# A change to a kernel

A Trainium2 kernel in raw Bass. Each change is traced through the code before it is run; then its result is given, and at the end why.

## The inputs

From the reference program:

~~~python
D_MODEL = 1024
BATCH = 1
SEQ = 512
DEPTH = 2
CHUNK = 64
REC_CHUNK = 16
Q_BLOCK = 128
N_MEM = 256
EPS = 1e-6
MASK_VALUE = -1e30
LB_FLOOR = 1e-30
MLA_HEADS = 4
MLA_Q_LORA = 256
MLA_KV_LORA = 256
MLA_NOPE = 128
MLA_ROPE = 64
MLA_V = 128
MLA_QK = MLA_NOPE + MLA_ROPE
ROPE_THETA = 10000.0
GLA_HEADS = 4
GLA_DK = 32
GLA_DV = 64
GLA_GATE_RANK = 16
GLA_TAU = 16.0
HGRN_HEADS = 4
HGRN_DK = 64
HGRN_DV = 64
D_MIX = MLA_HEADS * MLA_V + GLA_HEADS * GLA_DV + HGRN_HEADS * HGRN_DV
IN_SIZES = (
    MLA_Q_LORA, MLA_KV_LORA, MLA_ROPE,
    GLA_HEADS * GLA_DK, GLA_HEADS * GLA_DK, GLA_HEADS * GLA_DV,
    GLA_GATE_RANK, GLA_HEADS * GLA_DV,
    HGRN_HEADS * HGRN_DK, HGRN_HEADS * HGRN_DK,
    HGRN_HEADS * HGRN_DV, HGRN_HEADS * HGRN_DV,
)
P_IN = sum(IN_SIZES)
CA_HEADS = 4
CA_HEAD_DIM = 128
D_FF = 2816
CONV_WIDTH = 3
kernel_name = 'hybrid_mla_gla_hgrn2_memory_convglu'
~~~

The reference program's inputs, by name, type and shape:

~~~text
x: float32 [1, 512, 1024]
mem: float32 [1, 256, 1024]
positions: int32 [1, 512]
norm_mix: float32 [2, 1024]
w_in: float32 [2, 1024, 2384]
mla_q_lat_norm: float32 [2, 256]
w_q_up: float32 [2, 256, 768]
mla_kv_lat_norm: float32 [2, 256]
w_kv_up: float32 [2, 256, 1024]
mla_q_norm: float32 [2, 192]
mla_k_norm: float32 [2, 192]
gla_w_gate: float32 [2, 16, 128]
gla_b_gate: float32 [2, 128]
gla_out_norm: float32 [2, 64]
hgrn_lb_logits: float32 [2, 256]
hgrn_out_norm: float32 [2, 64]
w_mix_out: float32 [2, 1024, 1024]
norm_ca: float32 [2, 1024]
norm_mem: float32 [2, 1024]
w_ca_q: float32 [2, 1024, 512]
w_ca_kv: float32 [2, 1024, 1024]
ca_q_norm: float32 [2, 128]
ca_k_norm: float32 [2, 128]
w_ca_out: float32 [2, 512, 1024]
norm_ffn: float32 [2, 1024]
w_ffn_in: float32 [2, 1024, 5632]
ffn_conv_w: float32 [2, 3, 2816]
ffn_conv_b: float32 [2, 2816]
w_ffn_out: float32 [2, 2816, 1024]
~~~

## The kernel

This version passes the check below. Parts that the changes do not touch are left out, as marked.

~~~python
def build_trunk(nc, A, out):
    import concourse.bass as bass
    from concourse import mybir
    from contextlib import ExitStack
    import math
    import numpy as np
    f32, f32r, bf16 = mybir.dt.float32, mybir.dt.float32r, mybir.dt.bfloat16
    i32, u8 = mybir.dt.int32, mybir.dt.uint8
    ACT, ALU, AX = mybir.ActivationFunctionType, mybir.AluOpType, mybir.AxisListType
    P = 128
    DEPTH, D, P_IN = A["w_in"].shape
    SEQ = A["x"].shape[1]
    NM = A["mem"].shape[1]
    NT, KD, MT = SEQ // P, D // P, NM // P
    QL, KVL = A["w_q_up"].shape[1], A["w_kv_up"].shape[1]
    NH = 4
    NOPE = VD = P
    QK = A["w_q_up"].shape[2] // NH
    ROPE = QK - NOPE
# ... lines 20 to 25 left out
    EPS, MASKED, TAU, THETA, LB_FLOOR, BLOCK = 1e-6, -1e30, 16.0, 10000.0, 1e-30, 64
# ... lines 27 to 48 left out
    spread_of, at = {}, 0
    for name, n in (("mla_q_norm", QK), ("mla_k_norm", QK), ("gla_out_norm", GDV), ("hgrn_out_norm", HDV)):
        spread_of[name] = (at, n)
# ... lines 52 to 106 left out
    def half_of(name, w, nk_all, half, k0=0):
# ... lines 108 to 110 left out
    for half in range(2):
# ... lines 112 to 126 left out
    for half in range(2):
# ... lines 128 to 132 left out
    LG = (8, 8, 6)
    assert sum(LG) == FC and NT == 4 and D == 2 * HALF
    LG_FIRST = tuple(sum(LG[:g]) for g in range(len(LG)))
    PRODUCTS = (("a11", "b11"), ("a12", "b21"), ("s2", "t2"), ("s1", "t1"), ("s3", "t3"), ("s4", "b22"), ("a22", "t4"))
    A_AT = {"a11": 0, "a12": 1, "a22": 2, "s1": 3, "s2": 4, "s3": 5, "s4": 6}
# ... lines 138 to 144 left out
        k0, two, half = LG_FIRST[g] + 4 * s, int(name[1]) - 1, column_half(layer, int(name[2]) - 1)
# ... lines 146 to 157 left out
    RAW, SPLIT, SLAB = 3, 3, 1024
# ... lines 159 to 176 left out
        before = sum(len(T_AT) * len(pair_slabs(j)) for j in range(g))
        return past(layer, "t_done") + before + T_AT[name] * len(pair_slabs(g)) + s + 1
    with ExitStack() as ctx:
# ... lines 180 to 185 left out
        ident = sb("ident", [P, P])
        ones = sb("ones", [P, P])
        pair_eye = sb("pair_eye", [P, P])
        LEVELS = (2, 4, 8, 16, 32, 64)
# ... lines 190 to 202 left out
        small = sb("small", [P, 636])
        KB = 1024
        ARENA = 157 * KB
        arena = sb("arena", [P, ARENA // 4])
        base = nc.sbuf_base - ARENA
        def place(name, kb, shape, dt=f32):
            size = 4 * int(np.prod(shape[1:]))
            assert int(kb * KB) + size <= ARENA, name
            return nc.alloc_sbuf_tensor_at(name, shape, dt, offset=base + int(kb * KB))
        x_hi = place("x_hi", 0, [P, KD, SEQ], f32r)
        x_lo = place("x_lo", 16, [P, KD, SEQ], f32r)
        R0, R1, R2, R3, R4, R5, R6 = 32, 48, 72, 80, 104, 125, 141
# ... lines 215 to 218 left out
        x_tok = place("x_tok", R3, [P, NT, D])
        h_sq = place("h_sq", R4, [P, KD, SEQ])
# ... lines 221 to 232 stand in the diff
        q_sq = place("q_sq", R1, [P, NT, NH * QK])
        k_sq = place("k_sq", R0 + 8, [P, NT, NH * NOPE])
        ya_hi, ya_lo = place("ya_hi", R3 + 4, [P, NH, SEQ], f32r), place("ya_lo", R3 + 12, [P, NH, SEQ], f32r)
        yb_hi, yb_lo = place("yb_hi", R1 + 8, [P, NH, SEQ], f32r), place("yb_lo", R1 + 16, [P, NH, SEQ], f32r)
        Qx = [[place(f"Qx{x}_{i}", kb, [P, NH, SEQ]) for i, kb in enumerate((16 * x, 16 * x + 8))] for x in range(2)]
        qk = place("qk", R3 + 14, [P, 3, SEQ])
        decay_x = place("decay_x", R3 + 20, [P, 3, SEQ // 2])
        o_tok = place("o_tok", R1, [P, NT, 512])
        k_hat = place("k_hat", R1 + 8, [P, 3, NT, P])
# ... lines 242 to 287 left out
        pb = [ctx.enter_context(nc.psum_tensor(f"bank{i}", [P, 512], f32)) for i in range(8)]
# ... lines 289 to 300 left out
        S = {n: ctx.enter_context(nc.semaphore(n)) for n in names}
# ... lines 302 to 316 left out
        def chain(eng, sem):
            count = [0]
            def link(ins):
                count[0] += 1
                ins.then_inc(sem, 1)
                eng.wait_ge(sem, count[0])
# ... lines 323 to 328 stand in the diff
        R_CK, R_CQ = 186, 210
        R_QK, R_O, R_KR = 260, 420, 548
        DIAG = 516
        FLIGHT = 3
        def pv_after(base):
# ... lines 334 to 340 stand in the diff
        SWEEP_UNITS = (2, 4, 3, 3, 2, 4)
# ... lines 342 to 347 left out
            return decay_x[rows_, f, SEQ // 2 - 2 * n:SEQ // 2 - n]
# ... lines 349 to 366 stand in the diff
        def past(layer, name):
            return layer * PER_LAYER[name]
# ... lines 369 to 375 left out
        with nc.Block() as block:
            arrivals, total = {}, [0] * RAW
            @block.sync
            def _(sp):
# ... lines 380 to 392 left out
                def out_weights(layer, g, name, s, nk):
                    if s:
                        pass
                    elif g:
                        last_use = {"b12": 4, "b22": 5, "b11": 6, "b21": 6}[name]
                        sp.wait_ge(S["out_lo"], out_los[slab_of(layer, ("out", g - 1, last_use, pair_slabs(g - 1)[-1][0]))])
                    elif name == "b21" and layer == LAST:
                        sp.wait_ge(S["hk_evac"], 2 * NT)
# ... lines 401 to 407 stand in the diff
                for layer in range(DEPTH):
                    for i, (nk, cols, src) in enumerate(slabs):
# ... lines 410 to 413 left out
                        if i == slab_at["q_up", 0]:
                            sp.dma_start(w_gate[ROPE:ROPE_LR, :], A["gla_w_gate"][layer]).then_inc(S["spread_in"], 16)
                            for name, (c, n) in spread_of.items():
# ... lines 417 to 423 stand in the diff
                            for m in range(MT):
                                sp.dma_start(mem_tok[:, m, :], A["mem"][0, m * P:(m + 1) * P, :]).then_inc(S["mem_in"], 16)
# ... lines 426 to 469 left out
                pool.tensor_tensor(even[0], odd[1], even[2], ALU.mult).then_inc(S["pair_prod"], 1)
# ... lines 471 to 510 left out
            def _(pool):
# ... lines 512 to 537 left out
                for layer in range(DEPTH):
                    for i, (nk, cols, src) in enumerate(slabs):
# ... lines 540 to 554 left out
                        pool.tensor_tensor(w_lo[gi % SPLIT][:, c0:n], whole[:, c0:n],
# ... lines 556 to 564 stand in the diff
                            for z, name in enumerate(("mla_q_norm", "mla_k_norm")):
                                g1, g2 = (spread_col(name)[:, x:x + ROPE // 2].unsqueeze(1).to_broadcast([P, NT, ROPE // 2])
                                          for x in (NOPE, NOPE + ROPE // 2))
                                for j, (g_, table) in enumerate(((g1, cos), (g2, sin), (g2, cos), (g1, sin))):
                                    pool.tensor_tensor(rot_tab[:, 4 * z + j], table[:, :, :], g_, ALU.mult
                                                       ).then_inc(S["tab_done"], 1)
# ... lines 571 to 589 left out
            def _(pe):
# ... lines 591 to 599 left out
                for layer in range(DEPTH):
                    def mark(ins, sem):
                        ins.then_inc(sem, 1)
                        count[id(sem)] = count.get(id(sem), 0) + 1
                        return sem, count[id(sem)]
                    def claim(b):
                        if b in freed:
                            pe.wait_ge(*freed[b])
# ... lines 608 to 714 left out
                    def token_group(names, bs, cols, x, k0, ready, done, evac, nt=NT, before={}, x2=None, k2=None, opened=False, turned=False, skip=0):
                        nk_all = sum(flat[slab_of(layer, n)][0] for n in names)
                        k = 0
                        for i, n in enumerate(names):
# ... lines 719 to 721 left out
                            for kk in range(flat[slab_of(layer, n)][0]):
# ... lines 723 to 728 left out
                                for t in range(nt):
# ... lines 730 to 735 left out
                                    if k == nk_all - 1:
                                        last = mark(mm, done)
                                k += 1
# ... lines 739 to 744 stand in the diff
                        items = NH * n_groups
                        for i in steps or range(items + pv_after(base)):
                            if i < items:
                                hd, b = i // n_groups, score_banks[i % len(score_banks)]
                                claim(b)
                                c = 0
                                for t in groups[i % n_groups]:
                                    n = n_keys(t)
                                    mm = score(pb[b][:, c:c + n], hd, t, n)
                                    c += n
                                mark(mm, S["score_mm"])
                                freed[b] = (S["score_exp"], past(layer, "score_exp") + base + i + 1)
                            j = i - FLIGHT
                            if 0 <= j < items:
                                b = turn_banks[j % len(turn_banks)]
                                claim(b)
                                pe.wait_ge(S["probs_done"], past(layer, "probs_done") + base + j + 1)
                                for c in range(0, sum(n_keys(t) for t in groups[j % n_groups]), P):
                                    mm = pe.transpose(pb[b][:, c:c + P], pr[j % FLIGHT][:, c:c + P], ident[:, :])
                                mark(mm, S["probsT_mm"])
                                freed[b] = (S["probsT_evac"], past(layer, "probsT_evac") + base + j + 1)
                            j = i - pv_after(base)
                            if 0 <= j < items and j % n_groups == n_groups - 1:
                                hd = j // n_groups
                                b = pv_banks[hd % len(pv_banks)]
                                claim(b)
                                pe.wait_ge(S["probsT_evac"], past(layer, "probsT_evac") + base + j + 1)
                                n_blocks = n_keys(NT - 1) // P
                                for n in range(n_blocks):
                                    q0 = q_from(n)
# ... lines 775 to 781 stand in the diff
                    def lat_evac(n):
# ... lines 783 to 864 left out
                    def diagonals(pair):
                        claim(3)
                        if pair:
                            pe.wait_ge(S["pair_prod"], past(layer, "pair_prod") + 1)
                        else:
                            pe.wait_ge(S["qk_prod"], past(layer, "qk_prod") + 1)
                        for n in range(NT):
                            for f in range(3):
                                c, hs = (8 * n, slice(0, NH)) if f == 0 else (8 * n + NH + 2 * (f - 1), slice(NH, NH + 2))
                                for half in HALVES:
                                    mm = pe.matmul(pb[3][half, c:c + hs.stop - hs.start], qk[:, f, n * P + half.start:n * P + half.stop],
                                                   head_of[:, hs], start=True, stop=True)
# ... lines 877 to 888 stand in the diff
                        m = LEVELS[li]
                        pe.wait_ge(S["qx_done"], past(layer, "qx_done") + 2 * li + x + 1)
                        pe.wait_ge(S["k_level"], past(layer, "k_level") + 2 * li + x + 1)
                        for n in range(NT):
# ... lines 893 to 904 left out
                            if n % 2:
                                mark(mm, S["sweep_mm"])
                                freed[b] = (S["swept"], past(layer, "swept") + 4 * li + b + 1)
                            if n == 1:
# ... lines 909 to 920 stand in the diff
# ... lines 921 to 925 left out
# ... lines 926 to 932 stand in the diff
                            if k % 2 and c == NT - 1 and (whole or half):
                                released[slab_of(layer, ("mix", 0, k // 2))] = mark(mm, S["slab_used"])
# ... lines 935 to 1002 left out
                    def project(name, nk, ready, x, base, half, k0=0, before={}, x2=None, k2=None, turned=True, skip=0):
                        token_group([(name, half, n) for n in range((nk + 1) // 2)], PROJ_BANKS[base // H_ADDS][half], HALF, x, k0, ready,
                                    S["proj_mm"], (S["h_added"], past(layer, "h_added") + base + NT * half), before=before, x2=x2, k2=k2, opened=skip > 0, turned=turned, skip=skip)
# ... lines 1006 to 1048 left out
                    def first_head_out(i):
# ... lines 1050 to 1056 stand in the diff
                                    (x_hi[:, NH, :], x_lo[:, NH, :]), True, False)
                    def steps(*some):
# ... lines 1059 to 1061 left out
                        attend(MLA_ITEMS, CA_BANKS, CA_GROUPS, ca_score, lambda t: NM, lambda n: 0,
# ... lines 1063 to 1069 stand in the diff
                        banks, opens, _, _ = OUT_OF[q]
                        o = A_AT[a]
                        for s, nk in pair_slabs(g):
                            wh, wl = use(("out", g, q, s))
                            for j in range(nk):
                                pair = 2 * s + j
                                pe.wait_ge(S["p_lo_done"], past(layer, "p_lo_done") + 3 * (LG_FIRST[g] // 2 + pair) + {0: 1, 1: 2, 2: 2}.get(o, 3))
# ... lines 1077 to 1111 left out
            def _(act_):
# ... lines 1113 to 1129 left out
                for layer in range(DEPTH):
# ... lines 1131 to 1173 left out
                        inverse_rms(small[:, r_col + 8:r_col + 12], small[:, r_col + 4:r_col + 8], pb[6][:, 0:NT], D, S["r_done"])
# ... lines 1175 to 1180 stand in the diff
                        items = NH * n_groups
                        def exponentials(i):
                            hd, c = i // n_groups, 0
                            act_.wait_ge(S["score_max"], past(layer, "score_max") + base + i + 1)
                            if i >= FLIGHT:
                                act_.wait_ge(S["probsT_mm"], past(layer, "probsT_mm") + base + i - FLIGHT + 1)
                            for t in groups[i % n_groups]:
                                n, st = n_keys(t), ATT + base // MLA_ITEMS * NH * NT + hd * NT + t
                                ex = act_.activation(pr[i % FLIGHT][:, c:c + n], pb[score_banks[i % len(score_banks)]][:, c:c + n], ACT.Exp,
                                                     bias=small[:, st + 32:st + 33], scale=scale(hd, t),
                                                     accum_out=small[:, st + 64:st + 65])
                                c += n
                            ex.then_inc(S["score_exp"], 1)
                        def turned(j):
# ... lines 1195 to 1201 stand in the diff
                                                     pb[turn_banks[j % len(turn_banks)]][:, c:c + nb * P].rearrange("p (n q) -> p n q", n=nb), ACT.Copy)
                                c += nb * P
                            ev.then_inc(S["probsT_evac"], 1)
                        for i in range(items + pv_after(base)):
                            if i < items and not turns_first:
                                exponentials(i)
                            if 0 <= i - FLIGHT < items:
                                turned(i - FLIGHT)
                            if i < items and turns_first:
                                exponentials(i)
# ... lines 1212 to 1218 stand in the diff
                        f, r0, dk = (0, GDK * hd, GDK) if x == 0 else (1 + hd // 2, HDK * (hd % 2), HDK)
                        r = slice(r0, r0 + dk)
                        dst, src = (odd_blocks(a, LEVELS[li]) for a in (Qx[x][li % 2][r, hd:hd + 1, :], Q[r, f:f + 1, :]))
                        ex = act_.activation(dst, src, ACT.Copy)
                        if hd == NH - 1:
                            ex.then_inc(S["qx_done"], 1)
# ... lines 1225 to 1317 left out
                    act_.activation(decay[:, 0, :], decay[:, 0, :], ACT.Exp, scale=1.0 / TAU).then_inc(S["gate_done"], 1)
                    def qkT(z, ts):
                        dn, dr = ((qT_n, qT_r), (kT_n, kT_r))[z]
                        for t in ts:
                            b = 2 * (t % 2)
                            act_.wait_ge(S["qkT_mm"], past(layer, "qkT_mm") + 2 * (z * NT + t) + 1)
                            act_.activation(dn[:, :, t * P:(t + 1) * P], pb[b][:, :].rearrange("p (h q) -> p h q", h=NH),
# ... lines 1325 to 1337 stand in the diff
                    link(act_.activation(K[:, 1:3, :], decay[:, 1:3, :], ACT.Sigmoid, scale=-1.0))
# ... lines 1339 to 1353 left out
                    def recurrent_values(ts):
                        for t in ts:
                            act_.wait_ge(S["tok_mm"], past(layer, "tok_mm") + NT + t + 1)
                            act_.activation(ci_tok[:, t, :], pb[4 + t][:, 0:256], ACT.Copy, scale=r_mix(t))
                            act_.activation(sg_tok[:, t, 256:512], pb[4 + t][:, 256:512], ACT.Copy, scale=r_mix(t)).then_inc(S["tok_evac"], 1)
# ... lines 1359 to 1366 stand in the diff
                        if i == 2:
                            ahead(("cig", 1))
                        if i == 7:
                            ahead(("cig", 2))
# ... lines 1371 to 1390 stand in the diff
                                    expand(li + 1, x, hd)
                        if li == len(LEVELS) - 2:
# ... lines 1393 to 1395 left out
                    for f in range(3):
                        act_.wait_ge(S["khat_t"], past(layer, "khat_t") + f + 1)
# ... lines 1398 to 1519 left out
            def _(dve):
# ... lines 1521 to 1564 left out
                for layer in range(DEPTH):
                    def low_half(w, name, k):
                        dve.wait_ge(S["x_hi_done"], past(layer, "x_hi_done") + w * KD + k + 1)
                        dve.scalar_tensor_tensor(x_lo[:, k, :], h[:, k, :], gain_of(layer + w // 3, name, k), x_hi[:, k, :].bitcast(f32),
                                                 ALU.mult, ALU.subtract).then_inc(S["x_lo_done"], 1)
                    def h_squares(w, half):
                        dve.wait_ge(S["h_sq_done"], past(layer, "h_sq_done") + (w - 1) * KD + (half + 1) * NT)
                        c = half * NT
                        link(dve.tensor_tensor(h_sq[:, c:c + 2, :], h_sq[:, c:c + 2, :], h_sq[:, c + 2:c + 4, :], ALU.add))
# ... lines 1574 to 1579 stand in the diff
                        items = NH * n_groups
                        lo_after = pv_after(base) + (0 if causal else 1)
                        for i in range(items + lo_after):
                            if i < items:
                                g_ = groups[i % n_groups]
                                bank, c = pb[score_banks[i % len(score_banks)]], 0
# ... lines 1586 to 1605 left out
                            if 0 <= j < items:
# ... lines 1607 to 1610 left out
                                for k, t in enumerate(g_):
                                    n = n_keys(t)
                                    last = dve.tensor_scalar(pr[j % FLIGHT][:, c:c + n], pr[j % FLIGHT][:, c:c + n],
                                                             small[:, st + 96 + k:st + 97 + k], None, ALU.mult)
                                    c += n
                                last.then_inc(S["probs_done"], 1)
# ... lines 1617 to 1623 stand in the diff
                            between(i)
                    def add_to_h(base, half, between=lambda c: None):
                        if base == 0 and layer == 0:
                            dve.wait_ge(S["h_in"], KD)
                        for c in range(NT):
                            k = half * NT + c
                            dve.wait_ge(S["proj_mm"], past(layer, "proj_mm") + base + k + 1)
# ... lines 1631 to 1854 left out
                    def next_queries(x, m):
                        f = slice(1, 3) if x else slice(0, 1)
                        if m == 0:
                            ins = dve.tensor_tensor(Q[:, f, :], Q[:, f, :], decay[:, f, :], ALU.mult)
                        else:
                            q = odd_blocks(Q[:, f, :], m)
                            d = block_decay(m, slice(0, P), f).rearrange("p f (b two) -> p f b two", two=2)[:, :, :, 0:1]
                            ins = dve.tensor_tensor(q, q, d.to_broadcast([P, 1 + x, SEQ // (2 * m), m]), ALU.mult)
# ... lines 1863 to 1877 left out
                    def first_queries(i):
# ... lines 1879 to 1883 left out
                        if i == 7:
                            dve.wait_ge(S["pair_prod"], past(layer, "pair_prod") + 1)
                        if i in (7, 8):
                            next_queries(i - 7, 1)
                        if i == FIRST_SWEEP:
# ... lines 1889 to 1895 stand in the diff
                    for li in range(1, len(LEVELS)):
# ... lines 1897 to 1911 left out
                            dve.tensor_tensor(new, new, own, ALU.mult).then_inc(S["state_done"], 1)
                        else:
                            dve.tensor_tensor(new, u[:, :].rearrange("p (h x) -> p h x", x=64), own, ALU.mult).then_inc(S["state_done"], 1)
# ... lines 1915 to 2020 left out
~~~

## The check

Each version is built for the chip and then run in the instruction-level simulator with its race detector on. The run must end, and the outputs must be finite and agree with the reference within bounds. A version can fail by a data race, a semaphore race, a deadlock, NaN or inf, wrong values, a read of memory that it has not written, or a refusal by the build. The simulator fills memory that was never written with NaN and refuses most reads of bytes that still belong to an earlier tile.

## Change 1, to the kernel above

~~~diff
--- before.py
+++ after.py
@@ -221,12 +221,12 @@
         h_tok = place("h_tok", R4 + 17, [P, NT, D])
         lat_hi = place("lat_hi", R0, [P, 4, SEQ], f32r)
         lat_lo = place("lat_lo", R0 + 8, [P, 4, SEQ], f32r)
-        probsT = place("probsT", R0, [P, NT, SEQ])
+        probsT = [place(f"probsT{i}", R0 + 2 * i, [P, SEQ]) for i in range(4)]
         probs = [place(f"probs{i}", R0 + 8 + 2 * i, [P, SEQ]) for i in range(3)]
         lat = place("lat", R1, [P, 4, SEQ])
         lat_sq = place("lat_sq", R1 + 8, [P, 4, SEQ])
         qT_n, kT_n = place("qT_n", R1, [P, NH, SEQ]), place("kT_n", R1 + 8, [P, NH, SEQ])
-        qT_r = place("qT_r", R1 + 16, [P, NH, SEQ])
+        qT_r = place("qT_r", R1 + 16, [P, 2, SEQ])
         kT_r = place("kT_r", R3, [P, 2, SEQ])
         v_tok = place("v_tok", R2, [P, NT, NH * VD])
         q_tok, k_tok = place("q_tok", R3, [P, NT, NH * QK]), place("k_tok", R3 + 12, [P, NT, NH * QK])
@@ -323,6 +323,13 @@
             return link
         MLA_GROUPS, CA_GROUPS = ((0, 1), (2,), (3,)), ((0, 1), (2, 3))
         MLA_ITEMS = NH * len(MLA_GROUPS)
+        MLA_PV = MLA_ITEMS // 2
+        def mla_item(i):
+            pair, g = divmod(i // 2, len(MLA_GROUPS))
+            return 2 * pair + i % 2, MLA_GROUPS[g]
+        def mla_probs(i):
+            hd, ts = mla_item(i)
+            return probsT[i % 4][:, :].rearrange("p (n q) -> p n q", q=len(ts) * P)
         H_ADDS = 2 * NT
         ADDS = 2 * len(PRODUCTS)
         ATT, R_MIX, R_CA, R_FFN, R_LAT, R_MEM = 0, 128, 140, 152, 164, 180
@@ -334,7 +341,7 @@
             return FLIGHT + (2 if base else 1)
         FOURS = (tuple(range(4)), tuple(range(4, 8)))
         PROJ_BANKS = ((FOURS[1], FOURS[0]), ((2, 3, 4, 5), (0, 1, 6, 7)), (FOURS[1], FOURS[0]), (FOURS[0], FOURS[1]))
-        MLA_BANKS, CA_BANKS = ((0, 1), (2,), (3,)), ((4, 5, 3), (6, 7), (0, 1))
+        CA_BANKS = ((4, 5, 3), (6, 7), (0, 1))
         CIG_UNITS = {1: 4, **{i: 1 for i in range(3, 15)}}
         EXPANDS = 9
         FIRST_SWEEP = 13
@@ -349,18 +356,18 @@
         def odd_blocks(a, m):
             return a.rearrange("p f (b two m) -> p f b two m", two=2, m=m)[:, :, :, 1, :]
         PER_LAYER = dict(
-            spread_in=16 * (1 + len(spread_of)), mem_in=16 * MT, zeroed=6, pair_prod=1, lat_sq_sum=2, tab_done=8,
+            spread_in=16 * (1 + len(spread_of)), mem_in=16 * MT, zeroed=4, pair_prod=1, lat_sq_sum=2, tab_done=8,
             qk_prod=1, scores_base=2 * NT, decays_done=len(BLOCKS), k_level=2 * len(BLOCKS), h_sq_done=3 * KD, h_sq_sum=3, r_cols_mm=2, rope_mm=1, lat_mm=4,
             r_mm=2, feat_mm=len(FEATS), lat_ss_mm=1, rope_t=1, q_mm=2 * NT, k_mm=NT, v_mm=NT, tok_mm=2 * NT, qkT_mm=4 * NT,
-            gate_mm=1, diag_mm=2, score_mm=20, probsT_mm=20, pv_mm=2 * NH, sweep_mm=4 * len(LEVELS), khat_t=3, u_mm=NT - 1,
+            gate_mm=1, diag_mm=2, score_mm=20, probsT_mm=20, pv_mm=MLA_PV + NH, sweep_mm=4 * len(LEVELS), khat_t=3, u_mm=NT - 1,
             o_mm=NT, yT_mm=4, proj_mm=2 * H_ADDS, memT_mm=KD // 2, ckv_mm=2 * MT, cq_mm=NT, ckT_mm=2, cqT_mm=NT, ffn_mm=2 * FC,
             x_hi_done=3 * KD, cig_half=1, r_done=2, lat_sq_done=4, lat_hi_done=4, r_lat_done=1, rope_evac=1, q_evac=2 * NT, sq_done=2 * NT,
             k_evac=NT, v_evac=NT, qk_r=2 * NT, tok_evac=2 * NT, f_sig=1, q_silu=1, qkT_evac=4 * NT, gate_exp=1, gate_done=1,
-            diag_evac=2, score_exp=20, probsT_evac=20, pv_hi=2 * NH, qx_done=2 * len(LEVELS), khat_evac=3, o_sq_done=NT, o_evac=NT, o_r=NT,
+            diag_evac=2, score_exp=20, probsT_evac=20, pv_hi=MLA_PV + NH, qx_done=2 * len(LEVELS), khat_evac=3, o_sq_done=NT, o_evac=NT, o_r=NT,
             yT_hi=4, sg_done=1, sg_scaled=NT, mem_r=1, m_hi_done=KD, ckv_evac=2 * MT, ck_r=1, cq_evac=NT, ckT_evac=2, cqT_evac=NT, cq_r=NT,
             silu_done=2 * FC, x_lo_done=3 * KD, r_bc_done=2, lat_evac=4, rope_lr_done=1,
             lat_lo_done=4, feat_evac=len(FEATS), qk_ss=2 * NT, qk_done=2 * NT, kr_done=1, q_scaled=1, gate_min=1, score_max=20,
-            probs_done=20, q_level=2 * len(LEVELS) + 4, pv_lo=2 * NH, swept=4 * len(LEVELS), state_done=NT - 1, o_ss=NT,
+            probs_done=20, q_level=2 * len(LEVELS) + 4, pv_lo=MLA_PV + NH, swept=4 * len(LEVELS), state_done=NT - 1, o_ss=NT,
             o_done=NT - 1, last_o_done=1, yT_lo=4, p_hi_done=3 * FC // 2, p_lo_done=3 * FC // 2, sums_done=FC // 2,
             t_done=len(T_AT) * sum(len(pair_slabs(g)) for g in range(len(LG))), out_mm=ADDS * len(LG), c_added=ADDS * len(LG),
             b_in=16 * sum(len(pair_slabs(g)) for g in range(len(LG))), h_added=2 * H_ADDS, m_lo_done=KD, ck_ss=1, ck_done=1, cq_ss=NT, gate_ready=FC, act_ready=FC)
@@ -401,7 +408,7 @@
                     elif name == "b11":
                         sp.wait_ge(S["r_bc_done"], past(layer, "r_bc_done") + 2)
                     else:
-                        sp.wait_ge(S["pv_mm"], past(layer, "pv_mm") + 2 * NH)
+                        sp.wait_ge(S["pv_mm"], past(layer, "pv_mm") + MLA_PV + NH)
                     sp.dma_start(B_HOME[layer][name][:, 2 * s:2 * s + nk, :], b_part(layer, g, name, s, nk)).then_inc(b_in[name], 16)
                 for t in range(NT - 1):
                     x_tile(t)
@@ -417,7 +424,7 @@
                                 sp.dma_start(spread[:, c:c + n], A[name][layer].partition_broadcast(P)
                                              ).then_inc(S["spread_in"], 16)
                         if i == slab_at["mix", 1, 0]:
-                            sp.wait_ge(S["pv_mm"], past(layer, "pv_mm") + NH)
+                            sp.wait_ge(S["pv_mm"], past(layer, "pv_mm") + MLA_PV)
                             sp.wait_ge(S["gate_done"], past(layer, "gate_done") + 1)
                             sp.wait_ge(S["probsT_mm"], past(layer, "probsT_mm") + MLA_ITEMS)
                             sp.wait_ge(S["sweep_mm"], past(layer, "sweep_mm") + 4 * len(LEVELS))
@@ -556,9 +563,6 @@
                                            w_hi[gi % SPLIT][:, c0:n].bitcast(f32), ALU.subtract).then_inc(S["lo_split"], 1)
                         if 2 <= gi < 2 + len(LEVELS):
                             pairs_of(gi - 2)
-                        if i == SPLIT - 1:
-                            for half in range(2):
-                                pool.memset(qT_r[:, 2 * half:2 * half + 2, :], 0.0).then_inc(S["zeroed"], 1)
                         if i == slab_at["kv_up", 1]:
                             pool.wait_ge(S["spread_in"], past(layer, "spread_in") + 16 * (1 + len(spread_of)))
                             pool.wait_ge(S["tables_done"], 2)
@@ -739,6 +743,48 @@
                             released[slab_of(layer, n)] = last if k == nk_all else mark(mm, S["slab_used"])
                         for t in range(nt):
                             freed[bs[t]] = (evac[0], evac[1] + t + 1)
+                    def latent_attention(between):
+                        for i in range(MLA_ITEMS + 4):
+                            if i < MLA_ITEMS and i % 2 == 0:
+                                hd, ts = mla_item(i)
+                                spans, c = [], 0
+                                for t in ts:
+                                    spans.append((slice(t * P, (t + 1) * P), slice(c, c + (t + 1) * P), (t + 1) * P))
+                                    c += (t + 1) * P
+                                for a in range(2):
+                                    claim(a)
+                                    for q, o, n in spans:
+                                        pe.matmul(pb[a][:, o], qT_n[:, hd + a, q], kT_n[:, hd + a, 0:n], start=o.start == 0, stop=False, skip_group_check=True)
+                                for q, o, n in spans:
+                                    last = []
+                                    for a in range(2):
+                                        r = slice(ROPE * a, ROPE * (a + 1))
+                                        last.append(pe.matmul(pb[a][:, o], qT_r[r, hd // 2, q], kT_r[r, hd // 2, 0:n], start=False, stop=o.stop == c, skip_group_check=True))
+                                for a in range(2):
+                                    mark(last[a], S["score_mm"])
+                                    freed[a] = (S["score_exp"], past(layer, "score_exp") + i + a + 1)
+                            j = i - FLIGHT
+                            if 0 <= j < MLA_ITEMS:
+                                claim(2)
+                                pe.wait_ge(S["probs_done"], past(layer, "probs_done") + j + 1)
+                                for c in range(0, sum(t + 1 for t in mla_item(j)[1]) * P, P):
+                                    mm = pe.transpose(pb[2][:, c:c + P], probs[j % FLIGHT][:, c:c + P], ident[:, :])
+                                mark(mm, S["probsT_mm"])
+                                freed[2] = (S["probsT_evac"], past(layer, "probsT_evac") + j + 1)
+                            j = i - 4
+                            if 0 <= j and j % 2:
+                                claim(3)
+                                pe.wait_ge(S["probsT_evac"], past(layer, "probsT_evac") + j + 1)
+                                for a in range(2):
+                                    hd, ts = mla_item(j - 1 + a)
+                                    w = len(ts) * P
+                                    for n in range(ts[-1] + 1):
+                                        q0 = max(0, n - ts[0]) * P
+                                        mm = pe.matmul(pb[3][:, 256 * a + q0:256 * a + w], v_tok[:, n, hd * VD:(hd + 1) * VD], mla_probs(j - 1 + a)[:, n, q0:w],
+                                                       start=n == 0, stop=n == ts[-1])
+                                mark(mm, S["pv_mm"])
+                                freed[3] = (S["pv_lo"], past(layer, "pv_lo") + j // 2 + 1)
+                            between(i)
                     def attend(base, banks, groups, score, n_keys, q_from, values, pT, pr, steps=None, between=lambda i: None):
                         score_banks, turn_banks, pv_banks = banks
                         n_groups = len(groups)
@@ -775,7 +821,7 @@
                                     mm = pe.matmul(pb[b][:, q0:SEQ], values(n, hd), pT[hd % len(pT)][:, n, q0:SEQ],
                                                    start=(n == 0), stop=(n == n_blocks - 1))
                                 mark(mm, S["pv_mm"])
-                                freed[b] = (S["pv_lo"], past(layer, "pv_lo") + base // MLA_ITEMS * NH + hd + 1)
+                                freed[b] = (S["pv_lo"], past(layer, "pv_lo") + MLA_PV + hd + 1)
                             between(i)
                     if layer == 0:
                         transpose_x()
@@ -877,12 +923,14 @@
                         mark(mm, S["diag_mm"])
                         freed[3] = (S["diag_evac"], past(layer, "diag_evac") + pair + 1)
                     def dense_between(i):
+                        if i == 8:
+                            diagonals(1)
                         first = sum(CIG_UNITS.get(j, 0) for j in range(i))
                         for u in range(first, first + CIG_UNITS.get(i, 0)):
                             ts = (2 * (u % 2), 2 * (u % 2) + 1)
                             tok_unit("cig", 1, u // 2, ts)
-                        if i in (3, 7):
-                            diagonals(i == 7)
+                        if i == 3:
+                            diagonals(0)
                         if i == FIRST_SWEEP:
                             level(0, 0)
                     def level(li, x, middle=lambda: None):
@@ -909,12 +957,7 @@
                                 middle()
                     pe.wait_ge(S["qkT_evac"], past(layer, "qkT_evac") + 4 * NT)
                     pe.wait_ge(S["v_evac"], past(layer, "v_evac") + NT)
-                    pe.wait_ge(S["zeroed"], past(layer, "zeroed") + 2)
-                    def mla_score(o, hd, t, n):
-                        pe.matmul(o, qT_n[:, hd, t * P:(t + 1) * P], kT_n[:, hd, 0:n], start=True, stop=False)
-                        return pe.matmul(o, qT_r[:, hd, t * P:(t + 1) * P], kT_r[:, hd // 2, 0:n], start=False, stop=True)
-                    attend(0, MLA_BANKS, MLA_GROUPS, mla_score, lambda t: (t + 1) * P, lambda n: n * P,
-                           lambda n, hd: v_tok[:, n, hd * VD:(hd + 1) * VD], [probsT], probs, between=dense_between)
+                    latent_attention(dense_between)
                     mixed = [0]
                     def mix_units(some):
                         for u in range(mixed[0], mixed[0] + some):
@@ -926,7 +969,7 @@
                             if k == 0:
                                 claim(4 + c)
                             if c == 0:
-                                pe.wait_ge(S["pv_lo"], past(layer, "pv_lo") + k + 1)
+                                pe.wait_ge(S["pv_lo"], past(layer, "pv_lo") + len(MLA_GROUPS) * (k // 2 + 1))
                             ts = slice(0, SEQ) if whole else slice(half * SEQ // 2, (half + 1) * SEQ // 2)
                             mm = product(pb[4 + c][:, ts], (wh[:, k % 2, c * P:(c + 1) * P], wl[:, k % 2, c * P:(c + 1) * P]),
                                          (ya_hi[:, k, ts], ya_lo[:, k, ts]), k == 0, False)
@@ -1050,7 +1093,7 @@
                         if i != 2 * 1 + 1 + pv_after(MLA_ITEMS):
                             return
                         wh, wl = use(("cao", 0, 0))
-                        pe.wait_ge(S["pv_lo"], past(layer, "pv_lo") + NH + 1)
+                        pe.wait_ge(S["pv_lo"], past(layer, "pv_lo") + MLA_PV + 1)
                         for c, b in enumerate(PROJ_BANKS[1][0]):
                             claim(b)
                             product(pb[b][:, :], (wh[:, 0, c * P:(c + 1) * P], wl[:, 0, c * P:(c + 1) * P]),
@@ -1063,7 +1106,7 @@
                                lambda n, hd: ckv_tok[:, n, HALF + hd * P:HALF + (hd + 1) * P], cprobsT, cprobs, some, first_head_out)
                     memory_half(1, before={1: operands_turned, 2: lambda: steps(0, 1), 3: lambda: steps(2)})
                     steps(*range(3, NH * len(CA_GROUPS) + pv_after(MLA_ITEMS)))
-                    project("cao", NH, lambda k: (S["pv_lo"], past(layer, "pv_lo") + NH + k + 1), X, H_ADDS, 0, k0=NH, skip=1)
+                    project("cao", NH, lambda k: (S["pv_lo"], past(layer, "pv_lo") + MLA_PV + k + 1), X, H_ADDS, 0, k0=NH, skip=1)
                     project("cao", NH, None, X, H_ADDS, 1, k0=NH)
                     def out_product(g, q):
                         a, name = PRODUCTS[q]
@@ -1175,6 +1218,41 @@
                     def r_of_rows(n):
                         act_.wait_ge(S["r_mm"], past(layer, "r_mm") + n + 1)
                         inverse_rms(r_bc[:, :], r_bc[:, :], pb[4][:, :], D, S["r_bc_done"])
+                    def latent_attention(between):
+                        def exponentials(i):
+                            (hd, ts), c = mla_item(i), 0
+                            act_.wait_ge(S["score_max"], past(layer, "score_max") + i + 1)
+                            if i >= FLIGHT:
+                                act_.wait_ge(S["probsT_mm"], past(layer, "probsT_mm") + i - FLIGHT + 1)
+                            for t in ts:
+                                n, st, k = (t + 1) * P, ATT + hd * NT + t, R_QK + 128 + 4 * t + hd
+                                ex = act_.activation(probs[i % FLIGHT][:, c:c + n], pb[i % 2][:, c:c + n], ACT.Exp, bias=small[:, st + 32:st + 33],
+                                                     scale=small[:, k:k + 1], accum_out=small[:, st + 64:st + 65])
+                                c += n
+                            ex.then_inc(S["score_exp"], 1)
+                        def turned(j):
+                            (hd, ts), c = mla_item(j), 0
+                            act_.wait_ge(S["probsT_mm"], past(layer, "probsT_mm") + j + 1)
+                            if j >= 4:
+                                act_.wait_ge(S["pv_mm"], past(layer, "pv_mm") + (j - 4) // 2 + 1)
+                            for k, t in enumerate(ts):
+                                ev = act_.activation(mla_probs(j)[:, 0:t + 1, k * P:(k + 1) * P],
+                                                     pb[2][:, c:c + (t + 1) * P].rearrange("p (n q) -> p n q", q=P), ACT.Copy)
+                                c += (t + 1) * P
+                            ev.then_inc(S["probsT_evac"], 1)
+                        for i in range(MLA_ITEMS + 4):
+                            if 0 <= i - FLIGHT < MLA_ITEMS:
+                                turned(i - FLIGHT)
+                            if i < MLA_ITEMS:
+                                exponentials(i)
+                            j = i - 4
+                            if 0 <= j and j % 2:
+                                hd, ts = mla_item(j - 1)
+                                w = len(ts) * P
+                                act_.wait_ge(S["pv_mm"], past(layer, "pv_mm") + j // 2 + 1)
+                                act_.activation(ya_hi[:, hd:hd + 2, ts[0] * P:ts[0] * P + w], pb[3][:, :].rearrange("p (a q) -> p a q", a=2)[:, :, 0:w], ACT.Copy
+                                                ).then_inc(S["pv_hi"], 1)
+                            between(i)
                     def attend(base, banks, groups, n_keys, scale, pT, pr, y, turns_first, between):
                         score_banks, turn_banks, pv_banks = banks
                         n_groups = len(groups)
@@ -1195,7 +1273,7 @@
                             hd, c = j // n_groups, 0
                             act_.wait_ge(S["probsT_mm"], past(layer, "probsT_mm") + base + j + 1)
                             if j % n_groups == 0 and hd >= len(pT):
-                                act_.wait_ge(S["pv_mm"], past(layer, "pv_mm") + base // MLA_ITEMS * NH + hd - len(pT) + 1)
+                                act_.wait_ge(S["pv_mm"], past(layer, "pv_mm") + MLA_PV + hd - len(pT) + 1)
                             for t in groups[j % n_groups]:
                                 nb = n_keys(t) // P
                                 ev = act_.activation(pT[hd % len(pT)][:, 0:nb, t * P:(t + 1) * P],
@@ -1212,7 +1290,7 @@
                             j = i - pv_after(base)
                             if 0 <= j < items and j % n_groups == n_groups - 1:
                                 hd = j // n_groups
-                                act_.wait_ge(S["pv_mm"], past(layer, "pv_mm") + base // MLA_ITEMS * NH + hd + 1)
+                                act_.wait_ge(S["pv_mm"], past(layer, "pv_mm") + MLA_PV + hd + 1)
                                 act_.activation(y[:, hd, :], pb[pv_banks[hd % len(pv_banks)]][:, :], ACT.Copy).then_inc(S["pv_hi"], 1)
                             between(i)
                     def expand(li, x, hd):
@@ -1325,13 +1403,7 @@
                                             ACT.Copy, scale=gain_of(layer, "mla_qk_nope", 0) if z else 1.0).then_inc(S["qkT_evac"], 1)
                             act_.wait_ge(S["qkT_mm"], past(layer, "qkT_mm") + 2 * (z * NT + t) + 2)
                             two = pb[b + 1][:, 0:2 * P].rearrange("p (r q) -> p r q", r=2)
-                            if z:
-                                ev = act_.activation(dr[:, :, t * P:(t + 1) * P], two, ACT.Copy)
-                            else:
-                                for r in range(2):
-                                    half = slice(ROPE * r, ROPE * (r + 1))
-                                    ev = act_.activation(dr[half, r::2, t * P:(t + 1) * P], two[half], ACT.Copy)
-                            ev.then_inc(S["qkT_evac"], 1)
+                            act_.activation(dr[:, :, t * P:(t + 1) * P], two, ACT.Copy).then_inc(S["qkT_evac"], 1)
                     qkT(0, (0, 1))
                     ahead(("bvr", 1))
                     act_.wait_ge(S["feat_evac"], past(layer, "feat_evac") + 2)
@@ -1359,8 +1431,8 @@
                     def attention_between(i):
                         if i == FIRST_SWEEP + 1:
                             recurrent_values(range(NT))
-                        if i in (3, 7):
-                            pair = i == 7
+                        if i in (3, 8):
+                            pair = i == 8
                             act_.wait_ge(S["diag_mm"], past(layer, "diag_mm") + pair + 1)
                             c = DIAG + 8 * NT * pair
                             act_.activation(small[:, c:c + 8 * NT], pb[3][:, 0:8 * NT], ACT.Copy).then_inc(S["diag_evac"], 1)
@@ -1371,20 +1443,18 @@
                         if i == 11:
                             ahead(("cig", 3))
                         if i == EXPANDS:
-                            act_.wait_ge(S["zeroed"], past(layer, "zeroed") + 4)
+                            act_.wait_ge(S["zeroed"], past(layer, "zeroed") + 2)
                             act_.wait_ge(S["q_level"], past(layer, "q_level") + 4)
                         if EXPANDS <= i < EXPANDS + NH:
                             for e in (2 * (i - EXPANDS), 2 * (i - EXPANDS) + 1):
                                 expand(0, e // NH, e % NH)
-                    attend(0, MLA_BANKS, MLA_GROUPS, lambda t: (t + 1) * P,
-                           lambda hd, t: small[:, R_QK + 128 + 4 * t + hd:R_QK + 129 + 4 * t + hd],
-                           [probsT], probs, ya_hi, True, attention_between)
+                    latent_attention(attention_between)
                     for li, m in enumerate(LEVELS):
                         for x in range(2):
                             if li + 1 < len(LEVELS):
                                 act_.wait_ge(S["q_level"], past(layer, "q_level") + 4 + 2 * li + x + 1)
                                 if li == 0:
-                                    act_.wait_ge(S["zeroed"], past(layer, "zeroed") + 5 + x)
+                                    act_.wait_ge(S["zeroed"], past(layer, "zeroed") + 3 + x)
                                 else:
                                     act_.wait_ge(S["sweep_mm"], past(layer, "sweep_mm") + 4 * (li - 1) + 2 * (x + 1))
                                 for hd in range(NH):
@@ -1574,6 +1644,44 @@
                         if half:
                             link(dve.tensor_tensor(h_sq[:, 0:2, :], h_sq[:, 0:2, :], h_sq[:, c:c + 2, :], ALU.add))
                             dve.tensor_tensor(h_sq[:, 0, :], h_sq[:, 0, :], h_sq[:, 1, :], ALU.add).then_inc(S["h_sq_sum"], 1)
+                    def latent_attention(between):
+                        for i in range(MLA_ITEMS + 4):
+                            if i < MLA_ITEMS:
+                                (hd, ts), bank, c = mla_item(i), pb[i % 2], 0
+                                st = ATT + hd * NT + ts[0]
+                                dve.wait_ge(S["score_mm"], past(layer, "score_mm") + i + 1)
+                                for t in ts:
+                                    c += (t + 1) * P
+                                    last = dve.memset(bank[0:BLOCK, c - BLOCK:c], MASKED)
+                                link(last)
+                                c = 0
+                                for k, t in enumerate(ts):
+                                    last = dve.reduce_max(small[:, st + k:st + k + 1], bank[:, c:c + (t + 1) * P], AX.X)
+                                    c += (t + 1) * P
+                                link(last)
+                                c = R_QK + 128 + 4 * ts[0] + hd
+                                dve.scalar_tensor_tensor(small[:, st + 32:st + 32 + len(ts)], small[:, st:st + len(ts)], -1.0,
+                                                         small[:, c:c + 4 * len(ts) - 3:4], ALU.mult, ALU.mult).then_inc(S["score_max"], 1)
+                            j = i - 1
+                            if 0 <= j < MLA_ITEMS:
+                                (hd, ts), c = mla_item(j), 0
+                                st = ATT + hd * NT + ts[0]
+                                dve.wait_ge(S["score_exp"], past(layer, "score_exp") + j + 1)
+                                link(dve.reciprocal(small[:, st + 96:st + 96 + len(ts)], small[:, st + 64:st + 64 + len(ts)]))
+                                for k, t in enumerate(ts):
+                                    n = (t + 1) * P
+                                    last = dve.tensor_scalar(probs[j % FLIGHT][:, c:c + n], probs[j % FLIGHT][:, c:c + n], small[:, st + 96 + k:st + 97 + k], None, ALU.mult)
+                                    c += n
+                                last.then_inc(S["probs_done"], 1)
+                            j = i - 4
+                            if 0 <= j and j % 2:
+                                hd, ts = mla_item(j - 1)
+                                w = len(ts) * P
+                                y = slice(ts[0] * P, ts[0] * P + w)
+                                dve.wait_ge(S["pv_hi"], past(layer, "pv_hi") + j // 2 + 1)
+                                dve.tensor_tensor(ya_lo[:, hd:hd + 2, y], pb[3][:, :].rearrange("p (a q) -> p a q", a=2)[:, :, 0:w], ya_hi[:, hd:hd + 2, y].bitcast(f32),
+                                                  ALU.subtract).then_inc(S["pv_lo"], 1)
+                            between(i)
                     def attend(base, banks, groups, n_keys, scale, causal, pr, y_hi, y_lo, between):
                         score_banks, _, pv_banks = banks
                         n_groups = len(groups)
@@ -1617,7 +1725,7 @@
                             j = i - lo_after
                             if 0 <= j < items and j % n_groups == n_groups - 1:
                                 hd = j // n_groups
-                                y = base // MLA_ITEMS * NH + hd
+                                y = MLA_PV + hd
                                 dve.wait_ge(S["pv_hi"], past(layer, "pv_hi") + y + 1)
                                 dve.tensor_tensor(y_lo[:, hd, :], pb[pv_banks[hd % len(pv_banks)]][:, :], y_hi[:, hd, :].bitcast(f32), ALU.subtract
                                                   ).then_inc(S["pv_lo"], 1)
@@ -1889,7 +1997,7 @@
                             for x in range(2):
                                 queries_of_level(0, x)
                             copies_of_level(0, 0)
-                    attend(0, MLA_BANKS, MLA_GROUPS, lambda t: (t + 1) * P, R_QK + 128, True, probs, ya_hi, ya_lo, first_queries)
+                    latent_attention(first_queries)
                     copies_of_level(0, 1)
                     for x in range(2):
                         queries_of_level(1, x)
~~~

### Trace

1. The hunks in order.
   - `probsT` becomes four [P, 512] tiles at R0, R0+2, R0+4 and R0+6 (KB); `qT_r` shrinks to [P, 2, SEQ].
   - `MLA_PV`=6, `mla_item` and `mla_probs` are added; `MLA_BANKS` goes.
   - `PER_LAYER`: `zeroed` 6→4, and `pv_mm`/`pv_hi`/`pv_lo` 8→10.
   - SP waits on `pv_mm` are renumbered.
   - Pool drops the two `qT_r` memsets.
   - PE, ACT and DVE each gain a `latent_attention`; cross-attention offsets become `MLA_PV`.
   - `diagonals(1)` moves to i=8, before the `tok_unit` calls.
   - The PE wait on `zeroed`+2 goes; ACT's waits fall from 4 and 5+x to 2 and 3+x.
   - `qkT` writes `qT_r` in one copy.

2. Item order. `mla_item(i)`: i=0,1 are heads 0,1 with tiles (0,1); i=2,3 are tile 2; i=4,5 are tile 3; i=6..11 repeat for heads 2,3. Twelve items, six PV pairs. Score widths are 128+256=384, 384 and 512 columns, so each fits a bank. Cross-attention keeps base 12 and 8 items, so `score_mm` stays 20. PV totals are 6+4=10, which agrees.

3. Space and layout. `probsT` uses R0..R0+8 as before: `place` asserts on size and 4·512=2 KB each. `mla_probs` for two tiles is "p (n q) -> p n q" with q=256, so n=2; for one tile q=128, n=4. Tile 2 needs n=0..2, tile 3 needs n=0..3, and the pair needs n=0,1. All fit.

4. Rope operands. Before, `qT_r[half, r::2]` put row half r into heads r and r+2, zeros elsewhere, and the contraction ran over 128 rows. `two` index z holds a head pair z: old r::2 selects heads r, r+2 from `two[half]` indices 0,1. So head hd sits at rows 64·(hd%2), index hd//2. The new score uses `r = slice(64a, 64a+64)`, `qT_r[r, hd // 2]`, `kT_r[r, hd // 2]` with even hd: head hd+a. The same product without the zero rows. Both operands start at partition 0 or 64, and the output covers 128 partitions.

5. Row tiles in PSUM. Does a=0 (rows 0–63) running concurrently with a=1 (rows 64–127) share a bank? They go to `pb[0]` and `pb[1]`, which differ. But for one bank a, successive writes are the K=128 matmuls, then the same row tile a. The full-array matmuls for bank 0 and bank 1 precede; the Trainium skill's PSUM page warns of two different row tiles of one tiling mode writing one bank. Bank 1's last full matmul followed by rope a=0 on bank 0, then a=1 on bank 1: the full-array matmul occupies every row group, and the TensorE page says matmuls start and complete in program order. Only one row tile writes each bank, so this closes.

6. Accumulation flags. For ts=(0,1): `start=o.start == 0` is true for span 0 and false for span 1. `first_mm` on span 0 clears the whole bank's bits; span 1 at columns 128–383 finds them clear, overwrites and sets. Then the rope matmuls with start=False add. Stop is only on the last span. Span 0's start precedes span 1, so nothing is cleared midway. `skip_group_check=True` covers the group check. Single-tile items: start true, then rope accumulates. Values stand.

7. Score banks. `claim(0)` and `claim(1)` wait for `score_exp` of items i−2+1 and i−2+2, set by `freed[a]` as i+a+1. DVE memset and reduce on `pb[i % 2]` come after `score_mm` i+1 and before `score_max`, and ACT reads after `score_max`. `mark` for a=0 and a=1 are attached to the last rope matmuls; item i's wait on `score_mm` i+1 is met by the a=0 matmul, whose in-order predecessors include every bank 0 write. Bank 1 may still be written while bank 0 is read: separate banks.

8. Scheduling cycle. PE at even i issues items i,i+1, waiting for `score_exp` i. ACT does `turned(i-3)` then `exponentials(i)`. At PE i=2: needs exp of 0 and 1. ACT at i=0,1 needs `score_max` 1,2 from DVE, which needs `score_mm` 1,2: fine. PE i=3: transposes 0, needs `probs_done` 1, from DVE at i=1 after `score_max` 2; fine. PE i=4: claims banks 0/1, needing `score_exp` 4. ACT exp(3) follows `turned(0)`, needing `probsT_mm` 1 issued at PE i=3. DVE `score_max` 4 at i=3 needs `score_mm` 4. Fine. PE i=4 then transposes 1: `probs_done` 2, DVE i=2; claim(2) waits `probsT_evac` 1, ACT i=3.
   PE i=5: transposes 2 (claim needs `probsT_evac` 2, ACT i=4, which needs `probsT_mm` 2, issued). j=1: PV waits `probsT_evac` 2. Fine. PE i=6: scores 6,7 need `score_exp` 6, i.e. exp(5) at ACT i=5. ACT i=4's exp(4) needs `probsT_mm` 2, met. ACT i=5: `turned(2)` needs `probsT_mm` 3 (PE i=5), then exp(5), then waits `pv_mm` 1 (PE i=5). Closed.
   PE i=7: PV j=3 waits `pv_lo` 1 by claim(3); DVE j=1 at i=5 waits `pv_hi` 1 from ACT i=5. Closed. ACT `turned(4)` at i=7 waits `pv_mm` 1; `turned(5)` the same; `turned(6)` at i=9 waits `pv_mm` 2, PE i=7. Closed. Last: PE i=15, j=11 waits `probsT_evac` 12, ACT i=14. Closed.

9. PV accumulation. In bank 3, `256*a` halves. a=0 has `start=n == 0` on columns 0..w; its group finishes before a=1's start clears the bank bits. Data stay. For ts=(0,1): n=0 gives q0=0, start; n=1 gives q0=128, stop. `mla_probs[:, 0, 0:256]` holds both tiles' block 0; n=1, q 128:256 only tile 1's. Written by `turned` k=1 with 0:2. Single tiles: `max(0, n-ts[0])*P` = 0 for n≤ts[0]. Good.

10. Bank 3 and diagonals. Old order at i=7 after `tok_unit`; now i=8. PE: `freed[3]` after diagonals(0) at i=3 is `diag_evac` 1; ACT copies at i=3 in its own between. PE i=5 claims it. At i=8 PE's claim(3) waits `pv_lo` 2 (PV of i=7; DVE i=7). ACT i=8 waits `diag_mm` 2, needing `pair_prod` 1.
    PE i=9's claim waits `diag_evac` 2 from ACT i=8. Who issues `pair_prod`? Pool, after Q/K work; the shown DVE `first_queries` at i=7 waits `pair_prod` too.
    Does `pair_prod` depend on something PE issues later? Pool's `pairs_of` call is in its slab loop, and its lead-in is left out; before, PE waited for it at i=7 after the i=7 `tok_unit`, now at i=8 before it, when items 0–7 units have run. Units through j=7 are a superset of those done before, so PE is no earlier in unit order: previously i=7's single unit also preceded. Equal.
    ACT's `ahead(("cig", 2))` stays at i=7, before the wait.

11. DVE's i=7 wait on `pair_prod`: before, DVE at i=7 sat at a similar place. If Pool needs slabs released by PE at i≤8, PE must reach them without DVE past i=7. PE i=7: `probs_done` 5 (DVE i=5), `pv_lo` 1; unit runs. PE i=8 scores 8,9 wait `score_exp` 8, ACT exp(7) at i=7, needing `score_max` 8 from DVE i=7, issued before `between(7)`. Closed.

12. `zeroed`. Old increments 1–2 were taken as the `qT_r` memsets by PE's wait +2; the rest were Pool's four in other lines (waits 4, 5+x≤6). New waits are 2, 3, 4, with total 4. Did the removed memsets carry an ordering wait? They had none. `qT_r` no longer needs zeroing since ACT writes both halves fully; its 4 KB are covered by 2×512×4. ACT's overwrite of that region earlier depended on the memsets only for write order, now gone.

13. `qT_r` write at R1+16 against earlier tenants (`yb_lo`, `q_sq` at R1 reaching past 16 KB). `q_sq` is 4·768·4=12 KB, ending at R1+12; `yb_lo` R1+16 belongs to the previous layer's `mix` projection, long consumed before `qkT`.

14. `ya` and mixing. `pv_lo` waits are 3·(k//2+1): heads 0,1 at 3; 2,3 at 6. Correct. `ya_lo` subtract reads bank 3 after `pv_hi`; ACT's `ya_hi` and DVE's write match shapes [P,2,w]. Does `ya_hi` at R3+4 overlap live data? `kT_r` at R3 is [P,2,512], 4 KB, ending R3+4. `ya_hi` spans R3+4..12, `ya_lo` R3+12..20, while `qk` at R3+14 spans 6 KB, R3+14..20, overlapping `ya_lo` heads from KB 2 up, that is heads 1–3. `qk` is read by PE in `diagonals(0)` at i=3 and `diagonals(1)` at i=8.

15. Is that overlap met now? `ya_lo` head 1 (R3+14..16) is `qk` index 0. DVE's first `ya_lo` write is at i=5, for heads 0 and 1, tiles 0,1, after `pv_hi` 1. Formerly head 1 came after items 3–5, later than i=7 (pv_after 4: item 5 at i=9), after the second diagonals; head 0 touched R3+12..14 only. Now at i=5 and 7 it writes R3+14..16 before `diagonals(1)` at i=8 reads `qk[:, f]` with f=0,1,2. Pool's `pair_prod` presumably refills `qk` from the pair products; the DVE wait on `pair_prod` at i=7 comes after DVE's i=5 write and does not order it. So the write of `ya_lo` head 1 lands either before the Pool refill, losing `ya_lo`, or after, damaging `qk` that PE reads at i=8.

16. The shape supports this: `qk` is [P, 3, SEQ] f32 = 6 KB at R3+14; `ya_lo` head 1 is R3+12+2 = R3+14. The DVE write at i=5 has no wait on `diag_mm` 2, and PE's diagonals(1) itself needs `pv_lo` 2, i.e. after DVE's second write to that head. So on every schedule `qk[:, 0, 0:384]` has been overwritten, or overwrites. Pool's `even[0]`, `even[2]` names are left out, so which tile the pair product writes is unseen, yet `diagonals` reads `qk` for both pairs.

17. Weighing. Semaphore counts, banks and dataflow close. The remaining fault is the shared `qk`/`ya_lo` bytes: the Pool product writes and the DVE subtraction at i=5 have nothing visible between them, since the DVE waits on `pair_prod` only at i=7. The race detector would be expected to report that pair of accesses first.

Verdict before the run: it fails with a data race (chance of passing: 14 in 100).

### Result

The version failed with a data race.

~~~text
RaceCondition: Single-core race (core 0)
WRITE(ya_lo_82) without proper synchronization with prior op WRITE(qk_89) which is Pool instruction #82, but this WRITE is only synchronized with Pool instructions through #72.
Prior Instruction I-855 :  PL TensorTensor wait:S[diag_mm]>=1 out=[dt.float32@qk_89_set:[[1536, 128], [2, 768]]] in=[dt.float32@Q_95_set+1:[[1536, 128], [2, 768]], dt.float32@K_96_set:[[1536, 128], [2, 768]]] op=AluOpType.mult  update:S[pair_prod]++1
Current Instruction I-13050 : DVE TensorTensor wait:S[pv_hi]>=1 out=[dt.float32r@ya_lo_82_set:[[2048, 128], [512, 2], [1, 256]]] in=[dt.float32@bank3_set:[[512, 128], [1, 512]], dt.float32@ya_hi_81_set:[[2048, 128], [512, 2], [1, 256]]] op=AluOpType.subtract  update:S[pv_lo]++1
~~~

## Trying a fix

Step 15 found it: the DVE subtraction into `ya_lo`, 512 columns by two heads, reaches head 1 at R3+14, where Pool #82 writes `qk`; DVE is synchronized only through #72. Both heads need bytes outside `qk`; the 4 KB freed behind `qT_r` can take `kT_r`, letting `ya_hi` and `ya_lo` move down.

~~~diff
--- before.py
+++ after.py
@@ -228,10 +228,10 @@
         qT_n, kT_n = place("qT_n", R1, [P, NH, SEQ]), place("kT_n", R1 + 8, [P, NH, SEQ])
         qT_r = place("qT_r", R1 + 16, [P, 2, SEQ])
-        kT_r = place("kT_r", R3, [P, 2, SEQ])
+        kT_r = place("kT_r", R1 + 20, [P, 2, SEQ])
         v_tok = place("v_tok", R2, [P, NT, NH * VD])
         q_tok, k_tok = place("q_tok", R3, [P, NT, NH * QK]), place("k_tok", R3 + 12, [P, NT, NH * QK])
         q_sq = place("q_sq", R1, [P, NT, NH * QK])
         k_sq = place("k_sq", R0 + 8, [P, NT, NH * NOPE])
-        ya_hi, ya_lo = place("ya_hi", R3 + 4, [P, NH, SEQ], f32r), place("ya_lo", R3 + 12, [P, NH, SEQ], f32r)
+        ya_hi, ya_lo = place("ya_hi", R3 + 2, [P, NH, SEQ], f32r), place("ya_lo", R3 + 10, [P, NH, SEQ], f32r)
         yb_hi, yb_lo = place("yb_hi", R1 + 8, [P, NH, SEQ], f32r), place("yb_lo", R1 + 16, [P, NH, SEQ], f32r)
         Qx = [[place(f"Qx{x}_{i}", kb, [P, NH, SEQ]) for i, kb in enumerate((16 * x, 16 * x + 8))] for x in range(2)]
~~~

`ya_lo` heads 0 and 1 now end at R3+14, where `qk` begins. Heads 2 and 3 do overlap `qk`, but their first write at i=11 follows `pv_mm` 4, which PE issues after `diagonals(1)`. `kT_r` fills R1+20 to R1+24, which the old `qT_r` owned. The risk is a left-out tile at R3+2 to R3+4 that lives beside `ya_hi` after the attention, or a second hidden fault. A pass is somewhat more likely. Chance of passing: 66 in 100.

The patched version passed the check.

The run confirms that the three moved tiles pass the simulator's check, and no chip ran them. It does not test the two placements apart. The cause misreads the output as "512 columns by two heads": it is 256 columns of each head, and 512 is the step between heads. The patch cures the fault by moving head 1 of `ya_lo` off the bytes of `qk`; heads 2 and 3 still share bytes with it and rest on the order through `pv_mm` 4. It adds no wait and keeps the paired heads. It gives up the 4 KB freed behind `qT_r`.

## Why change 1 failed

The rule, from the message, is that two writes with no order between them must not share bytes; the overlap comes from the placements. Before the change head 1 of `ya_lo` was first written at i=9, after DVE's wait on `pair_prod` in `first_queries` at i=7, and head 0 never touched `qk`. A chip would be harmed: either order loses `ya_lo` values or spoils the `qk` that `diagonals(1)` reads at i=8.

The trace in hindsight. The forecast of a data race was right. Steps 14 and 15 decided it. One aside is false: step 13 first has `q_sq` reaching past 16 KB, though its next sentence gives the right 12 KB, ending at R1+12; nothing rests on the aside. Step 16 and the refill in step 15 guessed which tile the pair product writes, since those lines are left out; the message settles it. Step 10 rested partly on Pool's left-out lead-in, and step 12 on the assignment of the `zeroed` counts to left-out memsets. The patched version passes, which is consistent with steps 8, 10 and 12 in the simulator.

To carry over. When a change makes a write come earlier, as by reordering which heads finish first, recompute in bytes which slices of it overlap a tile still being written or read. For each overlap, check that some chain of waits still orders the two accesses, or give them separate bytes.
